# A change to a kernel

A Trainium2 kernel in Tile. Each change is traced through the code before it is run; then its result is given, and at the end why.

## The inputs

From the reference program:

~~~python
D_MODEL = 1024
BATCH = 1
SEQ = 256
DEPTH = 2
GRID_W = 64
CTX_LEN = 256
HEAD_DIM = 64
N_MIXERS = 4
GROUP_W = D_MODEL // N_MIXERS
HEADS = GROUP_W // HEAD_DIM
KV_HEADS_A = HEADS // 2
KV_HEADS_D = HEADS // 2
DIFF_DIM = HEAD_DIM // 2
WINDOW = 128
BLOCK_Q = 128
NA_ROWS = 8
NA_COLS = 16
ROPE_BASE = 10000.0
N_EXPERTS = 16
N_EXPERT_GROUPS = 4
EXPERTS_PER_GROUP = N_EXPERTS // N_EXPERT_GROUPS
TOP_K = 2
D_EXPERT = D_MODEL // 2
MOE_BLOCK = 256
ADA_CHUNKS = 6
EPS = 1e-6
NEG = -1e30
F32 = jnp.float32
COL_SIZES = (HEADS * HEAD_DIM, KV_HEADS_A * HEAD_DIM, KV_HEADS_A * HEAD_DIM,
             HEADS * HEAD_DIM, HEADS * HEAD_DIM, HEADS * HEAD_DIM,
             HEADS * 2 * DIFF_DIM, HEADS * 2 * DIFF_DIM, HEADS * HEAD_DIM,
             HEADS * HEAD_DIM, KV_HEADS_D * HEAD_DIM, KV_HEADS_D * HEAD_DIM)
D_IN = sum(COL_SIZES)
kernel_name = "hybrid_headgroup_diffusion_moe_trunk"
_drawn_inputs = setup_inputs
def setup_inputs(seed: int = 0) -> dict:
    key = jax.random.key(seed)
    ks = jax.random.split(key, 23)
    D = D_MODEL
    def nrm(k, shape, s):
        return jax.random.normal(k, shape, jnp.float32) * s
    def gain(k, shape):
        return 1.0 + 0.02 * jax.random.normal(k, shape, jnp.float32)
    return {
        "x": nrm(ks[0], (BATCH, SEQ, D), 1.0),
        "c": nrm(ks[1], (BATCH, D), 1.0),
        "ctx": nrm(ks[2], (BATCH, CTX_LEN, D), 1.0),
        "c_ctx": nrm(ks[3], (D,), 1.0),
        "ada_w": nrm(ks[4], (DEPTH, D, ADA_CHUNKS * D), 0.25 * D ** -0.5),
        "ada_b": nrm(ks[5], (DEPTH, ADA_CHUNKS * D), 0.02),
        "norm_mix_g": gain(ks[6], (DEPTH, D)),
        "norm_ffn_g": gain(ks[7], (DEPTH, D)),
        "w_in": nrm(ks[8], (DEPTH, D, D_IN), D ** -0.5),
        "qk_g_win": gain(ks[9], (DEPTH, 2, HEAD_DIM)),
        "qk_g_na": gain(ks[10], (DEPTH, 2, HEAD_DIM)),
        "qk_g_diff": gain(ks[11], (DEPTH, 2, DIFF_DIM)),
        "qk_g_gqa": gain(ks[12], (DEPTH, 2, HEAD_DIM)),
        "sink_win": nrm(ks[13], (DEPTH, HEADS), 0.5),
        "rpb_na": nrm(ks[14], (DEPTH, HEADS, 2 * NA_ROWS - 1, 2 * NA_COLS - 1), 0.1),
        "lambda_diff": nrm(ks[15], (DEPTH, 4, DIFF_DIM), 0.1),
        "out_gain": gain(ks[16], (DEPTH, D)),
        "w_out": nrm(ks[17], (DEPTH, D, D), D ** -0.5),
        "router_w": nrm(ks[18], (D, N_EXPERTS), D ** -0.5),
        "router_b": nrm(ks[19], (N_EXPERTS,), 0.01),
        "w_gate": nrm(ks[20], (DEPTH, N_EXPERTS, D, D_EXPERT), D ** -0.5),
        "w_up": nrm(ks[21], (DEPTH, N_EXPERTS, D, D_EXPERT), D ** -0.5),
        "w_down": nrm(ks[22], (DEPTH, N_EXPERTS, D_EXPERT, D), D_EXPERT ** -0.5),
    }
def setup_inputs(seed=0):
    import zlib
    import numpy as np
    out = dict(_drawn_inputs(seed))
    spreads = {}
    factors = {'norm_mix_g': 5.553,
     'norm_ffn_g': 3.436,
     'qk_g_win': 8.0,
     'qk_g_na': 8.0,
     'qk_g_diff': 8.0,
     'qk_g_gqa': 8.0,
     'sink_win': 8.0,
     'rpb_na': 6.792,
     'lambda_diff': 4.655,
     'out_gain': 8.0}
    for name, (base, spread) in spreads.items():
        noise = np.random.default_rng([zlib.crc32(name.encode()), seed]).standard_normal(out[name].shape)
        drawn = base * np.exp(spread * noise) if base else spread * noise
        out[name] = __import__('jax').numpy.asarray(drawn.astype(out[name].dtype))
    for name, factor in factors.items():
        out[name] = (out[name] * factor).astype(out[name].dtype)
    return out
~~~

## The kernel

This version passes the check below. Parts that the changes do not touch are left out, as marked.

~~~python
import math
from contextlib import ExitStack, nullcontext
import numpy as np
import concourse.bass as bass
import concourse.tile as tile
from concourse import mybir
from concourse.ap import dram_disjoint_views
from concourse.masks import make_identity
F32 = mybir.dt.float32
F32R = mybir.dt.float32r
F16 = mybir.dt.float16
BF16 = mybir.dt.bfloat16
I32 = mybir.dt.int32
AF = mybir.ActivationFunctionType
OP = mybir.AluOpType
AX = mybir.AxisListType
D = 1024
L = 2
# ... lines 19 to 21 left out
NE = 16
# ... lines 23 to 33 left out
RWN = 1176
# ... lines 35 to 41 left out
def body(tc, a, dbg=None):
    nc = tc.nc
    ctx = ExitStack()
    V, S, G, PE = nc.vector, nc.scalar, nc.gpsimd, nc.tensor
    def pool(name, bufs=1, space=None, stack=None, side=None):
        kw = {} if space is None else dict(space=space)
        if side is not None:
# ... lines 49 to 70 left out
    state = dict(emit=0, dma=None)
# ... lines 72 to 88 left out
    def stream(out, in_):
        with tc.issue_after(state["dma"]) if state["dma"] is not None else nullcontext():
            state["dma"] = nc.sync.dma_start(out, in_).ins
    def pump():
        while slots_free and state["emit"] < len(jobs):
            nm, view, src = jobs[state["emit"]]
# ... lines 95 to 100 left out
            tv = t.rearrange("p (k n) -> p k n", n=view)
            stream(tv, src.rearrange("(k p) n -> p k n", p=128))
            issued.append((nm, x, tv))
            state["emit"] += 1
# ... lines 105 to 128 left out
    for l in range(L):
# ... lines 130 to 135 left out
        for i, nm in enumerate(order):
# ... lines 137 to 143 left out
        for e in range(NE + 1):
            for hk in range(2):
                for nm in ("w_gate", "w_up"):
                    if e < NE:
# ... lines 148 to 166 left out
    V.tensor_scalar(e1, e1, 1.0, None, op0=OP.add)
# ... lines 168 to 170 left out
    def load_X(p, src, ts, dma):
        xx = p.tile([128, len(ts), D], F32, name=f"x{ts[0]}")
        for i, t in enumerate(ts):
# ... lines 174 to 178 left out
    identr = const.tile([128, 128], F32R, name="identr")
    V.tensor_copy(identr, ident)
    sel4 = const.tile([128, 16], F32, name="sel4")
    V.tensor_copy(sel4, ident[:, 0:16])
    for c in range(1, 4):
        V.tensor_add(sel4, sel4, ident[:, 32 * c:32 * c + 16])
    iot = const.tile([128, 128], F32, name="iot")
    G.iota(iot, pattern=[[1, 128]], base=0, channel_multiplier=0, allow_small_or_imprecise_dtypes=True)
    iot1 = const.tile([128, 128], F32, name="iot1")
    G.iota(iot1, pattern=[[1, 128]], base=1, channel_multiplier=0, allow_small_or_imprecise_dtypes=True)
    pcol = const.tile([128, 1], F32, name="pcol")
    G.iota(pcol, pattern=[[1, 1]], base=0, channel_multiplier=1, allow_small_or_imprecise_dtypes=True)
    mhalf = const.tile([128, 32], F32, name="mhalf")
    V.memset(mhalf, -0.5)
    def late_consts():
        C = {}
        C["upper"] = const.tile([128, 128], BF16, name="upper")
        V.tensor_scalar(C["upper"], iot, pcol, None, op0=OP.is_gt)
        C["ones_b"] = const.tile([128, 128], BF16, name="ones_b")
        V.memset(C["ones_b"], 1.0)
        C["ind2"] = const.tile([128, 2], F32, name="ind2")
        V.memset(C["ind2"], 0.0)
        for c in range(2):
            V.memset(C["ind2"][64 * c:64 * c + 64, c:c + 1], 1.0)
        C["sel"] = const.tile([128, 4, 128], F32, name="selm")
        C["selm"] = C["sel"][0:8]
        for i in range(4):
            for c in range(2):
                V.tensor_copy(C["selm"][:, i, 64 * c:64 * c + 64],
                              ident[0:8, 2 * i + c:2 * i + c + 1].to_broadcast([8, 64]))
        C["tri"] = tri.rearrange("p (t n) -> p t n", n=128)
        V.tensor_scalar(C["tri"][:, 0], iot, pcol, -NEG, op0=OP.is_gt, op1=OP.mult)
        V.tensor_scalar(C["tri"][:, 1], iot, pcol, -NEG, op0=OP.is_lt, op1=OP.mult)
        half = C["half"] = const.tile([128, 2], F32, name="half")
        V.tensor_scalar(half[:, 0:1], pcol, 64.0, None, op0=OP.is_ge)
        V.tensor_scalar(half[:, 1:2], pcol, 32.0, half[:, 0:1], op0=OP.is_ge, op1=OP.add)
        V.tensor_scalar(half[:, 1:2], pcol, 96.0, half[:, 1:2], op0=OP.is_ge, op1=OP.add)
        for nm, n, b in (("rep64", 64, 0), ("rep32", 32, 64)):
            C[nm] = const.tile([128, 128], F16, name=nm)
            V.memset(C[nm], 0.0)
            for c in range(128 // n):
                V.tensor_copy(C[nm][b:b + n, n * c:n * c + n], ident[b:b + n, b:b + n])
        C["offs"] = const.tile([128, 2], F32, name="offs")
        V.memset(C["offs"][:, 0:1], 1024.0)
        V.memset(C["offs"][:, 1:2], 2048.0)
# ... lines 224 to 230 stand in the diff
        C["tie"] = const.tile([128, 4, 4], F32, name="tie")
        V.memset(C["tie"], 0.0)
        for i in range(1, 4):
            V.memset(C["tie"][:, i, 0:i], -1.2e-38)
        C["rwp"] = rwp
        V.memset(C["rwp"], 0.0)
        V.tensor_copy(C["rwp"][:, :, 0:16], pkv("rw").rearrange("p (k e) -> p k e", e=16))
        return C
    def rsqrt(out, x, d, c=1.0):
        V.tensor_scalar(x, x, 1.0 / (d * c * c), EPS / (c * c), op0=OP.mult, op1=OP.add)
        state["pow"] = G.tensor_tensor(out, x, mhalf[:x.shape[0], :x.shape[1]], op=OP.pow).ins
    modT = [const.tile([128, 2, 32], F32, name=f"modT{l}") for l in range(L)]
    amd = dram.tile([32, 512], F32, name="amd")
    acur = {}
    def ada_step(scr):
        l, cg, k = ada_run.pop(0)
        if k == 0:
            acur["p"] = psum("ada")
            ab = acur["b"] = scr.tile([128, 512], F32, name="abr")
            G.memset(ab, 0.0)
            for s in range(2):
                nc.scalar.dma_start(ab[s:128:32], a["ada_b"][l, 2048 * cg:2048 * cg + 2048].rearrange("(c n) -> c n", c=4))
        pa, ab = acur["p"], acur["b"]
        w = next_w(f"ada{l}{cg}")
        for c in range(4):
            PE.matmul(pa[32 * c:32 * c + 32], lhsT=sc[:, k], rhs=w[:, 0, 512 * c:512 * c + 512],
                      start=k == 0, stop=k == 7)
        done_w()
        if k < 7:
            return
        V.tensor_add(ab, pa, ab)
        if cg:
            for s in range(2):
                r0 = ((l * 2 + cg - 1) * 2 + s) * 4
                nc.scalar.dma_start(amd[r0:r0 + 4], ab[s:128:32])
        pt = psum("tr").rearrange("p (q n) -> p q n", n=128)
        for q in range(4):
            PE.transpose(pt[:, q], ab[:, 128 * q:128 * q + 128], ident)
        c0, c1, d0 = ((0, 4, 0), (2, 4, 16), (0, 2, 24))[cg]
        for s in range(2):
            V.tensor_copy(modT[l][:, s, d0:d0 + 4 * (c1 - c0)].rearrange("p (c q) -> p c q", q=4),
                          pt[:, :, 32 * c0 + s:32 * c1:32].rearrange("p q c -> p c q"))
    def ada_block(j, scr):
        pa = psum(("ada", "o")[j % 2])
        with tc.high_priority(200):
# ... lines 276 to 316 left out
    def lambdas(l):
# ... lines 318 to 324 left out
        V.tensor_scalar(lamt[:, 3:4], lamt[:, 2:3], lam_init, -1.0, op0=OP.add, op1=OP.mult)
# ... lines 326 to 332 left out
    def make_hT(l, hTh, hTl, scr, ready):
        gs = small.tile([128, 2, 8], F32, name="gs", bufs=1)
        for s in range(2):
            xns = []
            for t in (2 * s, 2 * s + 1):
# ... lines 338 to 340 left out
                V.tensor_scalar(xn, X[t], r, None, op0=OP.mult)
                xns.append(xn)
            V.scalar_tensor_tensor(gs[:, s], modT[l][:, s, 8:16], 1.0, pkv("nmg")[:, 8 * l:8 * l + 8],
                                   op0=OP.add, op1=OP.mult)
# ... lines 345 to 379 left out
    def products(acc, hT, wp, t, ks, first=True, last=True):
        hh, hl = hT
        c = slice(128 * t, 128 * t + 128)
        for k in ks:
            for i, (lh, rh) in enumerate(((hh, 0), (hl, 0), (hh, 1))):
                PE.matmul(acc, lhsT=lh[:, k, c], rhs=wp[k // 2][:, rh, k % 2], start=first and k == 0 and i == 0,
                          stop=last and k == 7 and i == 2)
    def begin(hT, scr, ws):
# ... lines 388 to 390 left out
        def norm(t):
            r = stat(t, scr)
            xn = scr.tile([128, D], F32, name="xn", bufs=4)
            V.tensor_scalar(xn, X[t], r, None, op0=OP.mult)
# ... lines 395 to 399 left out
        for kp in range(4):
# ... lines 401 to 405 left out
            V.scalar_tensor_tensor(gs[:, :, o], modT[0][:, :, 8 + 2 * kp:10 + 2 * kp], 1.0,
                                   pkv("nmg")[:, o].unsqueeze(1).to_broadcast([128, 2, 2]), op0=OP.add, op1=OP.mult)
# ... lines 408 to 423 left out
        stream(rw, bass.AP(tensor=a["rows"].tensor, offset=a["rows"].offset, ap=[[0, 128], [1, RWN]]))
        stream(cn, a["cn"])
        return {nm: accs}
    class Mixer:
# ... lines 428 to 432 left out
        def project(self, nm, tiles, done):
            l = self.l
            begun = self.begun.pop(nm, None)
            if begun is None:
# ... lines 437 to 439 left out
            for i, t in enumerate(tiles):
                if begun is None:
# ... lines 442 to 447 left out
                if later is not None:
# ... lines 449 to 454 left out
        def heads(self, nm, g, nh, d, rope, isq, v=None):
# ... lines 456 to 463 left out
            def done(t, acc):
# ... lines 465 to 470 left out
                if v is not None:
# ... lines 472 to 474 left out
                with prefer(self.l, -150, -100):
# ... lines 476 to 488 left out
                    V.scalar_tensor_tensor(u3, u3, -1.0 if isq else 1.0, r.unsqueeze(2).to_broadcast([128, nh, d]),
                                           op0=OP.mult, op1=OP.mult)
# ... lines 491 to 533 left out
        def scores(self, key, unit_q, units_k, t, k0):
            s = psum("S")
            n = len(units_k)
            for i, uk in enumerate(units_k):
# ... lines 538 to 546 left out
        def soft(self, s, t, k0, key, h, z, scale=-1.0):
# ... lines 548 to 552 left out
            if key == "B" and lat:
# ... lines 554 to 556 left out
                V.scalar_tensor_tensor(b3, b3, -1.0, cn[:, 384:448].unsqueeze(1).to_broadcast([128, 4, 64]),
                                       op0=OP.mult, op1=OP.add)
# ... lines 559 to 561 left out
            if key == "A":
                sk = rwv("sink")[:, 4 * self.l + h:4 * self.l + h + 1]
                V.tensor_scalar(nm[:, 1:2], sk, -1.0, nm_, op0=OP.mult, op1=OP.min)
                nm_ = nm[:, 1:2]
            if scale != -1.0:
                V.tensor_scalar(nm[:, 1:2], nm_, -scale, None, op0=OP.mult)
# ... lines 568 to 574 left out
        def attend(self, key, st):
# ... lines 576 to 584 left out
            for j in range(2):
                PTs = [self.sm.tile([128, 4, 256], F32, name="PT", bufs=self.nPT) for _ in range(2)]
                for tt in range(2):
                    for c in range(2):
# ... lines 589 to 595 left out
                        else:
# ... lines 597 to 601 left out
                            V.scalar_tensor_tensor(lr[:, 1:2], lr[:, 1:2], z, lamt[:, 3:4], op0=OP.mult, op1=OP.mult)
                            V.scalar_tensor_tensor(p[:, k0:512], p2[:, k0:512], lr[:, 1:2], p[:, k0:512],
                                                   op0=OP.mult, op1=OP.add)
# ... lines 605 to 646 left out
            for j in range(2):
                V.scalar_tensor_tensor(y[:, j], oT[:, 256 * j:256 * j + 256],
                                       pkv("og")[:, 8 * l + c0 + j:8 * l + c0 + j + 1],
                                       rb[:, 256 * j:256 * j + 256], op0=OP.mult, op1=OP.mult)
        def out_pass(self, keys, w, ts, gate, scr, eng):
            for t in ts:
                for h in range(2):
                    acc = psum("mm")
                    kk = [(key, i) for key in keys for i in range(2)]
                    for n, (key, i) in enumerate(kk):
                        PE.matmul(acc, lhsT=self.yT[key][:, t // 2, i, 128 * (t % 2):128 * (t % 2) + 128],
                                  rhs=w[key][:, i, 512 * h:512 * h + 512], start=n == 0, stop=n == len(kk) - 1)
                    z = scr.tile([128, 512], F32, name="z", bufs=2)
                    V.tensor_mul(z, acc, gate[t // 2][:, 512 * h:512 * h + 512])
                    x = X[t][:, 512 * h:512 * h + 512]
                    eng.tensor_add(x, x, z)
                yield t
    h2d = [dram.tile([512 - 256 * l, D], F32, name=f"h2d{l}") for l in range(L)]
    yd = [dram.tile([1024 - 512 * l, D], F32, name=f"yd{l}") for l in range(L)]
    x1d = dram.tile([256, D], F32, name="x1d")
    class Moe:
        def __init__(self, l, tiles, pers, scr):
            self.l, self.tiles, self.scr = l, tiles, scr
            nt = self.nt = len(tiles)
            CAP = self.CAP = CAPS[l]
            self.posm = pers.tile([128, nt, NE], F32, name="posm")
            self.mx = pers.tile([128, 2], F32, name="mx")
            self.mxi = pers.tile([1, 1], I32, name="mxi")
            self.persistent(pers)
            self.score = scr.tile([128, nt, 16], F32, name="score")
            ns = nt // 2
            self.gs = pers.tile([128, ns, 8], F32, name="gs")
            self.rwm, self.cb = [], scr.tile([128, ns, 16], F32, name="cb")
            for s in range(ns):
                V.scalar_tensor_tensor(self.gs[:, s], modT[l][:, s, 24:32], 1.0, pkv("nfg")[:, 8 * l:8 * l + 8],
                                       op0=OP.add, op1=OP.mult)
                rwm = scr.tile([128, 8, 32], F32, name=f"rwm{s}")
                V.tensor_mul(rwm, C["rwp"], self.gs[:, s].unsqueeze(2).to_broadcast([128, 8, 32]))
                self.rwm.append(rwm)
                pc = psum("S")
                for k in range(8):
                    PE.matmul(pc[:16, 0:1], lhsT=C["rwp"][:, k, 0:16], rhs=modT[l][:, s, 16 + k:17 + k],
                              start=k == 0, stop=k == 7)
                cc = scr.tile([16, 128], F32, name="cc")
                V.tensor_copy(cc, pc[:16, 0:1].to_broadcast([16, 128]))
                pb = psum("S")
                PE.matmul(pb[:, 0:16], lhsT=cc, rhs=ident[0:16, 0:16], start=True, stop=True)
                V.tensor_copy(self.cb[:, s], pb[:, 0:16])
        def persistent(self, pers):
            nt, CAP = self.nt, self.CAP
            self.wts = pers.tile([128, nt, 2], F32, name="wts")
            self.idx_g = pers.tile([CAP, NE], I32, name="idxg")
            self.idx64 = pers.tile([128, NE], I32, name="idx64")
# ... lines 700 to 707 stand in the diff
            nc.scalar.dma_start(nfg, bass.AP(tensor=a["norm_ffn_g"].tensor, offset=a["norm_ffn_g"].offset + l * D,
                                             ap=[[0, 128], [1, D]]))
            for s in range(2):
                gb = self.gb[s] = scr.tile([128, D], F32, name=f"gb{s}")
                sb = self.sb[s] = scr.tile([128, D], F32, name=f"sb{s}")
                bcast(sb, l, s, 3)
                bcast(gb, l, s, 4)
                V.scalar_tensor_tensor(gb, gb, 1.0, nfg, op0=OP.add, op1=OP.mult)
        def keep(self, i, t, r):
            h2 = self.scr.tile([128, D], F32, name="h2", bufs=3)
            nc.scalar.activation(h2, X[t], AF.Copy, scale=r)
            G.tensor_tensor(h2, h2, self.gb[t // 2], op=OP.mult)
            G.tensor_tensor(h2, h2, self.sb[t // 2], op=OP.add)
            nc.sync.dma_start(h2d[self.l][128 * i:128 * i + 128], h2)
        def token_tile(self, t):
            l, scr, i = self.l, self.scr, self.tiles.index(t)
            s = t // 2
            r = stat(t, scr)
            xT = scr.tile([128, 8, 128], F32, name="h2T", bufs=1)
            for hk in range(2):
                pt = psum("tr").rearrange("p (q n) -> p q n", n=128)
                for k in range(4):
                    PE.transpose(pt[:, k], X[t][:, 512 * hk + 128 * k:512 * hk + 128 * k + 128], ident)
                evac(xT[:, 4 * hk:4 * hk + 4], pt, every=2)
            pl = psum("S")[:, 0:128]
            for j in range(2):
                for c in range(4):
                    PE.matmul(pl[32 * c:32 * c + 32], lhsT=self.rwm[s][:, 2 * c + j], rhs=xT[:, 2 * c + j],
                              start=j == 0, stop=j == 1)
            lg = scr.tile([128, 128], F32, name="lg", bufs=2)
            S.activation(lg, pl, AF.Copy)
            plt = psum("S")[:, 0:16]
            PE.matmul(plt, lhsT=lg, rhs=sel4, start=True, stop=True)
            V.scalar_tensor_tensor(self.score[:, i], plt, r, self.cb[:, s], op0=OP.mult, op1=OP.add)
            S.activation(self.score[:, i], self.score[:, i], AF.Exp, scale=-1.0)
            self.keep(i, t, r)
        def route(self):
            l, scr, nt, CAP = self.l, self.scr, self.nt, self.CAP
            n16 = 16 * nt
            posm, score = self.posm, self.score
            sf = score.rearrange("p t e -> p (t e)")
            V.tensor_scalar(sf, sf, 1.0, None, op0=OP.add)
            V.reciprocal(sf, sf)
            sel = scr.tile([128, nt, 16], F32, name="sel")
            V.tensor_add(sel, score, rwv("rb").unsqueeze(1).to_broadcast([128, nt, 16]))
            def rank(src, g, nm):
                d = scr.tile([128, 512], F32, name="z", bufs=2)[:, :nt * g * 16].rearrange("p (n i j) -> p n i j", i=4, j=4)
                V.tensor_sub(d, src.unsqueeze(2).to_broadcast([128, nt * g, 4, 4]),
                             src.unsqueeze(3).to_broadcast([128, nt * g, 4, 4]))
                V.tensor_tensor(d, d, C["tie"].unsqueeze(1).to_broadcast([128, nt * g, 4, 4]), op=OP.is_gt)
                rk = scr.tile([128, nt * g, 4], F32, name="r" + nm)
                V.tensor_reduce(rk, d, axis=AX.X, op=OP.add)
                return rk
            sel4 = sel.rearrange("p t (g x) -> p (t g) x", x=4)
            rk = rank(sel4, 4, "e")
            V.scalar_tensor_tensor(sel4, rk, 2.0, sel4, op0=OP.is_lt, op1=OP.mult)
            gsc = scr.tile([128, nt * 4], F32, name="gsc")
            V.tensor_reduce(gsc, sel4, axis=AX.X, op=OP.add)
            gr = rank(gsc.rearrange("p (t g) -> p t g", g=4), 1, "g").rearrange("p t g -> p (t g)")
            V.tensor_scalar(gr, gr, 0.0, None, op0=OP.is_equal)
            grb = gr.unsqueeze(2).to_broadcast([128, nt * 4, 4])
            Mb = scr.tile([128, nt, 16], BF16, name="Mb")
            M = scr.tile([128, nt, 16], F32, name="M")
            oh = scr.tile([128, 2, nt, 16], F32, name="oh")
            for o in (Mb, M):
                V.scalar_tensor_tensor(o.rearrange("p t (g x) -> p (t g) x", x=4), rk, 2.0, grb, op0=OP.is_lt, op1=OP.mult)
            if CAP > 64:
                m4, o4 = (o.rearrange("p t (g x) -> p (t g) x", x=4) for o in (M, oh[:, 1]))
                V.memset(o4[:, :, 0], 0.0)
                V.tensor_mul(o4[:, :, 1], m4[:, :, 0], m4[:, :, 1])
                V.tensor_tensor(o4[:, :, 2], m4[:, :, 2], m4[:, :, 3], op=OP.is_gt)
                V.tensor_copy(o4[:, :, 3], m4[:, :, 3])
                V.tensor_sub(oh[:, 0], M, oh[:, 1])
            pp = psum("S")
            for i in range(nt + 1):
                for j in range(min(i + 1, nt)):
                    PE.matmul(pp[:, 16 * i:16 * i + 16], lhsT=C["upper"] if i == j else C["ones_b"], rhs=Mb[:, j],
                              start=j == 0, stop=j == min(i, nt - 1))
            V.scalar_tensor_tensor(posm, pp[:, :n16].rearrange("p (t e) -> p t e", e=16), 1.0, M, op0=OP.add, op1=OP.mult)
            self.tables(oh, M, pp)
        def tables(self, oh, M, pp):
            nt, scr, score, idv = self.nt, self.scr, self.score, self.idv
# ... lines 790 to 796 stand in the diff
            def rest():
                V.tensor_mul(wv, oh, score.unsqueeze(1).to_broadcast([128, 2, nt, 16]))
                V.tensor_reduce(w2, wv, axis=AX.X, op=OP.add)
                V.tensor_add(wsum, w2[:, 0], w2[:, 1])
                V.reciprocal(wsum, wsum)
                V.tensor_mul(self.wts.rearrange("p t k -> p k t"), w2, wsum.unsqueeze(1).to_broadcast([128, 2, nt]))
                V.tensor_reduce(self.mx[:, 0:1], pp[:, n16:n16 + 16], axis=AX.X, op=OP.max)
                V.tensor_copy(self.mxi, self.mx[0:1, 0:1])
            self.rest = rest
        def slot_batch(self, e0, n):
            nt, CAP, scr = self.nt, self.CAP, self.p2
            c4 = slice(e0, e0 + n)
            pi = psum("o")
            for ee in range(n):
                self.slots(CAP, lambda i: self.posm[:, i, e0 + ee:e0 + ee + 1], lambda i: self.idv[:, i, e0 + ee],
                           pi[:CAP, 2 * ee:2 * ee + 2], scr)
            V.tensor_scalar(self.idx_g[:, c4], pi[:CAP, 0:2 * n:2], 1024.0, None, op0=OP.add)
            dd = scr.tile([128, 8], F16, name="dd", bufs=2)
            V.tensor_scalar(dd[:CAP, :n], pi[:CAP, 1:2 * n:2], 2048.0, None, op0=OP.add)
            pr = psum("S")
            PE.matmul(pr[:, 0:n], lhsT=C["rep64"][:CAP], rhs=dd[:CAP, :n], start=True, stop=True)
            V.tensor_scalar(self.idx64[:, c4], pr[:, 0:n], 2.0, C["half"][:, 0:1], op0=OP.mult, op1=OP.add)
            if CAP > 64:
# ... lines 820 to 826 stand in the diff
            self.gsl = []
            for i in range(2):
                gt = t4k.tile([128, D], F32, name="t4k", bufs=4)
                G.memset(gt, 0.0)
                self.gsl.append(gt)
                self.gather(gt[:self.CAP], self.idx_g[:, i:i + 1])
        def slots(self, n, pos_ap, idv_ap, p_i, scr):
            nt = self.nt
            for i in range(nt):
                o_ = scr.tile([128, 128], F16, name="ohs", bufs=4)
                V.tensor_scalar(o_[:, :n], iot1[:, :n], pos_ap(i), None, op0=OP.is_equal)
                PE.matmul(p_i, lhsT=o_[:, :n], rhs=idv_ap(i), start=i == 0, stop=i == nt - 1)
        def gather(self, gt, ix):
            G.indirect_dma_start(out=gt, out_offset=None, in_=h2d[self.l][:, :],
# ... lines 841 to 850 stand in the diff
                pt = psum("tr").rearrange("p (q n) -> p q n", n=128)
                for k in range(4):
                    PE.transpose(pt[:, k, :n], gt[:n, 512 * hk + 128 * k:512 * hk + 128 * k + 128], ident[:n, :n])
                evac(xT[:, 4 * hk:4 * hk + 4], pt[:, :, :n], every=2)
            return xT
        def tokens(self, e):
            xT = self.to_xT(self.gsl[e % 2], self.CAP)
            if e == 0:
                self.slot_batch(2, 2)
            if e + 2 < NE:
                self.gather(self.gsl[e % 2][:self.CAP], self.idx_g[:, e + 2:e + 3])
            return xT
        def first(self, e, between=None):
            l, CAP = self.l, self.CAP
            xT = self.xt.pop(e)
            pa = psum("mm")
            pb = psum(("ada", "o")[e % 2]) if CAP > 64 else None
            for hk in range(2):
                w = [next_w(f"e{l}"), next_w(f"e{l}")]
                for k in range(4):
                    for c in range(2):
                        PE.matmul(pa[64 * c:64 * c + 64], lhsT=xT[:, 4 * hk + k, 0:64], rhs=w[c][:, k],
                                  start=hk == 0 and k == 0, stop=hk == 1 and k == 3)
                if CAP > 64:
                    for k in range(4):
                        for c in range(4):
                            PE.matmul(pb[32 * c:32 * c + 32, 0:256], lhsT=xT[:, 4 * hk + k, 64:96],
                                      rhs=w[c // 2][:, k, 256 * (c % 2):256 * (c % 2) + 256],
                                      start=hk == 0 and k == 0, stop=hk == 1 and k == 3)
                done_w(2)
                if hk == 0 and between is not None:
                    between()
            return pa, pb
        def tk(self):
            t = t4k.tile([128, D], F32, name="t4k", bufs=4)
            self.sg2 = t[64:128, 0:256]
            return t[0:64, 0:512], t[0:64, 512:1024]
        def wide(self):
            t = t4k.tile([128, D], F32, name="t4k", bufs=4)
            return t[:, 0:512], t[:, 512:1024]
        def hidden(self, pa, pb):
            p2 = self.p2
            sg, h = self.tk()
            S.activation(sg, pa[0:64], AF.Silu)
            V.tensor_mul(h, sg, pa[64:128])
            pt = psum("tr").rearrange("p (q n) -> p q n", n=64)
            n = 4
            for k in range(4):
                PE.transpose(pt[:, k], h[:, 128 * k:128 * k + 128], ident[0:64, 0:64])
            if pb is not None:
                h2 = p2.tile([64, 256], F32, name="hh2", bufs=2)
                S.activation(self.sg2, pb[0:64, 0:256], AF.Silu)
                V.tensor_mul(h2, self.sg2, pb[64:128, 0:256])
                for k in range(2):
                    PE.transpose(pt[:, 4 + k], h2[:, 128 * k:128 * k + 128], ident[0:64, 0:64])
                n = 6
            hT = p2.tile([128, 8 if self.CAP > 64 else 4, 64], F32, name="hT", bufs=2 if self.CAP > 64 else 1)
            S.activation(hT[:, :n], pt[:, :n], AF.Copy)
            self.hT = hT
        def second(self, e):
            l, hT = self.l, self.hT
            py = psum("S")
            py2 = psum("S") if self.CAP > 64 else None
            for hf in range(2):
                wd = next_w(f"e{l}")
                for g in range(2):
                    f = 2 * hf + g
                    for c in range(2):
                        PE.matmul(py[64 * c:64 * c + 64], lhsT=hT[:, f], rhs=wd[:, g, 512 * c:512 * c + 512],
                                  start=f == 0, stop=f == 3)
                if py2 is not None:
                    for g in range(2):
                        f = 2 * hf + g
                        for c in range(4):
                            PE.matmul(py2[32 * c:32 * c + 32, 0:256],
                                      lhsT=hT[:, 4 + f % 2, 32 * (f // 2):32 * (f // 2) + 32],
                                      rhs=wd[:, g, 256 * c:256 * c + 256], start=f == 0, stop=f == 3)
                done_w()
            self.store(e, py, py2)
        def gates(self, e):
            g = self.p2.tile([128, 768], F32, name="gsel", bufs=2)
            for i, h in ((0, slice(0, 512)), (1, slice(512, 768)))[:2 if self.CAP > 64 else 1]:
                S.activation(g[:, h], self.g5[1][:, h], AF.Copy, scale=self.isl[:, i, 1, e:e + 1])
                V.scalar_tensor_tensor(g[:, h], self.g5[0][:, h], self.isl[:, i, 0, e:e + 1], g[:, h],
                                       op0=OP.mult, op1=OP.add)
            return g
        def store(self, e, py, py2):
            p2 = self.p2
            g = self.gates(e)
            y = p2.tile([128, 512], F32, name="y", bufs=2)
            V.tensor_mul(y, py, g[:, 0:512])
# ... lines 942 to 949 stand in the diff
            self.fetch(0)
            p = self.first(0, lambda: self.fetch(1))
            for e in range(NE):
                if e % 4 == 0 and e + 4 < NE:
                    self.slot_batch(e + 4, 4)
                q = self.next(e, p)
                self.second(e)
# ... lines 957 to 963 stand in the diff
                self.xt[e] = self.tokens(e)
        def next(self, e, p):
            def between():
                self.hidden(*p)
                self.fetch(e + 2)
            if e + 1 < NE:
                return self.first(e + 1, between)
            self.hidden(*p)
        def overflow(self):
            l, nt, CAP, p2 = self.l, self.nt, self.CAP, self.p2
            state["dma"] = None
            v = nc.values_load(self.mxi[:1, :1], min_val=0, max_val=512)
            with tc.If(v > CAP):
                ecol = p2.tile([128, 1], F32, name="ecol")
                V.memset(ecol, 0.0)
                with tc.For_i(0, NE, 1) as ei:
                    eq = p2.tile([128, 16], F32, name="eq")
                    V.tensor_scalar(eq, iot[:, 0:16], ecol, None, op0=OP.is_equal)
                    V.tensor_scalar(ecol, ecol, 1.0, None, op0=OP.add)
                    pe_ = p2.tile([128, nt, 16], F32, name="pe_")
                    eqb = eq.unsqueeze(1).to_broadcast([128, nt, 16])
                    V.tensor_mul(pe_, self.posm, eqb)
                    pos = p2.tile([128, nt], F32, name="pos")
                    V.tensor_reduce(pos, pe_, axis=AX.X, op=OP.add)
                    idc = p2.tile([128, nt, 2], F16, name="idc")
                    for k in range(2):
                        V.tensor_mul(pe_, self.idv[:, :, :, k], eqb)
                        idf = p2.tile([128, nt], F32, name="idf")
                        V.tensor_reduce(idf, pe_, axis=AX.X, op=OP.add)
                        V.tensor_copy(idc[:, :, k], idf)
                    for b in range(-(-(128 * nt - CAP) // 128)):
                        posb = p2.tile([128, nt], F32, name="posb")
                        V.tensor_scalar(posb, pos, -float(CAP + 128 * b), None, op0=OP.add)
                        pi = psum("o")
                        self.slots(128, lambda i: posb[:, i:i + 1], lambda i: idc[:, i], pi[:, 0:2], p2)
                        ix = p2.tile([128, 2], I32, name="ix")
                        V.tensor_add(ix, pi[:, 0:2], C["offs"])
                        self.gather(self.gsl[0], ix[:, 0:1])
                        y = self.general(ei, self.to_xT(self.gsl[0], 128))
# ... lines 1003 to 1009 stand in the diff
                                r = mod_row(l, s, 5) + c
                                nc.sync.dma_start(g, amd[r:r + 1].to_broadcast([128, 512]))
                                if s:
                                    V.scalar_tensor_tensor(z, g, ms, z, op0=OP.mult, op1=OP.add)
                                else:
                                    V.tensor_scalar(z, g, ms, None, op0=OP.mult)
                            V.tensor_mul(y[:, h], y[:, h], z)
                        self.scatter(ix[:, 1:2], y, 1)
        def general(self, ei, xT):
            l, p2 = self.l, self.p2
            pgs = []
            for nm in ("w_gate", "w_up"):
                pg = psum("mm")
                for k in range(8):
                    wk = p2.tile([128, 1, 512], F32, name="wk", bufs=2)
                    nc.sync.dma_start(wk, a[nm][l, bass.ds(ei, 1), 128 * k:128 * k + 128].rearrange("e p n -> p e n"))
                    PE.matmul(pg, lhsT=xT[:, k], rhs=wk[:, 0], start=k == 0, stop=k == 7)
                pgs.append(pg)
            sg, h = self.wide()
            S.activation(sg, pgs[0], AF.Silu)
            V.tensor_mul(h, sg, pgs[1])
            pt = psum("tr").rearrange("p (q n) -> p q n", n=128)
            for k in range(4):
                PE.transpose(pt[:, k], h[:, 128 * k:128 * k + 128], ident)
            hT = p2.tile([128, 4, 128], F32, name="hT", bufs=2)
            S.activation(hT, pt, AF.Copy)
            y = p2.tile([128, D], F32, name="yo")
            for hf in range(2):
                py = psum("S")
                for f in range(4):
                    wk = p2.tile([128, 1, 512], F32, name="wk", bufs=2)
                    nc.sync.dma_start(wk, a["w_down"][l, bass.ds(ei, 1), 128 * f:128 * f + 128,
                                                      512 * hf:512 * hf + 512].rearrange("e p n -> p e n"))
# ... lines 1043 to 1051 stand in the diff
                yy[0] = self.early[t]
# ... lines 1053 to 1060 stand in the diff
    class MoeOnChip(Moe):
        def persistent(self, pers):
            self.tw = pers.tile([128, self.nt, NE, 2], F32, name="tw")
            self.ms = pers.tile([128, self.nt, NE], F32, name="ms")
            self.cnt = pers.tile([128, NE], F32, name="cnt")
            self.wsum = pers.tile([128, self.nt], F32, name="wsum")
            self.h2s = {}
        def keep(self, i, t, r):
            hi, lo = self.h2s[i] = [t4k.tile([128, D], F32R, name="t4k", bufs=4) for _ in range(2)]
            S.activation(hi, X[t], AF.Copy, scale=r)
            if i == 0:
                V.scalar_tensor_tensor(lo, X[t], r, hi.bitcast(F32), op0=OP.mult, op1=OP.subtract)
                return
            for c in range(2):
                h = slice(512 * c, 512 * c + 512)
                z = self.scr.tile([128, 512], F32, name="zn", bufs=2)
                G.tensor_scalar(z, X[t][:, h], r, None, op0=OP.mult)
                G.tensor_sub(lo[:, h], z, hi[:, h].bitcast(F32))
        def modulated(self, xT, px, d):
            sc, sh = self.gs[:, 0, d:d + 1], modT[self.l][:, 0, 16 + d:17 + d]
            if d % 2:
                V.tensor_scalar(xT, px, sc, sh, op0=OP.mult, op1=OP.add)
            else:
                S.activation(xT, px, AF.Identity, bias=sh, scale=sc)
        def tables(self, oh, M, pp):
            nt, scr, tw = self.nt, self.scr, self.tw
            n16 = 16 * nt
            ms, wsum = self.ms, self.wsum
            for t in range(nt):
                G.tensor_scalar(tw[:, t, :, 0], iot[:, 0:16], 0.0, C["tok"][:, t:t + 1], op0=OP.mult, op1=OP.add)
            V.tensor_mul(ms, M, self.score)
            V.tensor_copy(self.cnt, pp[:, n16:n16 + 16])
            def rest():
                V.tensor_reduce(wsum, ms, axis=AX.X, op=OP.add)
                V.reciprocal(wsum, wsum)
                V.tensor_mul(tw[:, :, :, 1], ms, wsum.unsqueeze(2).to_broadcast([128, nt, 16]))
                V.tensor_reduce(self.mx[:, 0:1], self.cnt, axis=AX.X, op=OP.max)
                V.tensor_copy(self.mxi, self.mx[0:1, 0:1])
            self.rest = rest
        def batch(self, e0):
            p2, nt, n = self.p2, self.nt, 4
            OH = []
            for t in range(nt):
                o = p2.tile([128, n, 2, 64], F32R, name=f"OH{t}")
                V.tensor_tensor(o, iot1[:, 0:64].unsqueeze(1).unsqueeze(1).to_broadcast([128, n, 2, 64]),
                                self.posm[:, t, e0:e0 + n].unsqueeze(2).unsqueeze(3).to_broadcast([128, n, 2, 64]),
# ... lines 1107 to 1121 left out
            self.OH, self.last = OH, mm.ins
# ... lines 1123 to 1141 left out
        def store(self, e, py, py2):
# ... lines 1143 to 1149 left out
            V.scalar_tensor_tensor(y, py, sw[:, 1:2], self.gate, op0=OP.mult, op1=OP.mult)
# ... lines 1151 to 1154 left out
            def add():
                for t in range(nt):
                    for c in range(2):
                        PE.matmul(self.acc[t, c], lhsT=oT[:, t], rhs=ys[:, c], start=False, stop=e == NE - 1)
            self.todo.append(add)
        def experts(self, p2):
# ... lines 1161 to 1167 left out
            with tc.issue_after(self.last):
# ... lines 1169 to 1173 left out
            for e in range(NE):
                q = self.next(e, p)
                if e % 4 == 2 and e + 2 < NE:
# ... lines 1177 to 1180 left out
                if e % 4 == 2 and e + 2 < NE:
# ... lines 1182 to 1199 left out
        def overflow(self):
            nt, CAP, p2 = self.nt, self.CAP, self.p2
            state["dma"] = None
            v = nc.values_load(self.mxi[:1, :1], min_val=0, max_val=512)
            with tc.If(v > CAP):
                ecol = p2.tile([128, 1], F32, name="ecol")
                V.memset(ecol, 0.0)
                with tc.For_i(0, NE, 1) as ei:
# ... lines 1208 to 1213 left out
                    for k, src in enumerate((self.posm, self.tw[:, :, :, 1])):
                        V.tensor_mul(pe_, src, eqb)
                        V.tensor_reduce(pos[:, :, k], pe_, axis=AX.X, op=OP.add)
                    for b in range(-(-(128 * nt - CAP) // 128)):
# ... lines 1218 to 1232 left out
                        for t in range(nt):
                            V.tensor_scalar(OH[t], OH[t], pos[:, t, 1:2], None, op0=OP.mult)
# ... lines 1235 to 1251 left out
    C = {}
    for l in range(L):
# ... lines 1254 to 1286 left out
        for g, g1 in zip(GROUPS, GROUPS[1:]):
            m.chunks(g)
            with tc.issue_after(state["pow"]):
# ... lines 1290 to 1295 left out
        dma = stream if NC[l] else nc.scalar.dma_start
# ... lines 1297 to 1383 left out
def _layout(i):
# ... lines 1385 to 1398 left out
    rows = np.zeros((RWN,), np.float32)
    for l in range(2):
        rows[448 * l:448 * l + 448] = np.concatenate([
            g["qk_g_win"][l].ravel(), g["qk_g_gqa"][l].ravel(), g["qk_g_diff"][l].ravel(), g["qk_g_na"][l].ravel()])
    rows[896:904] = g["sink_win"].ravel()
    rows[904:920] = g["router_b"]
    rows[920:1176] = g["lambda_diff"].ravel()
    o["rows"] = rows
# ... lines 1407 to 1434 left out
_NAMES = ["xc", "pk", "rows", "cn", "rpbt", "ada_w", "ada_b", "w_in", "w_out", "norm_ffn_g", "w_gate", "w_up", "w_down"]
# ... lines 1436 to 1451 left out
~~~

## The check

Each version is built for the chip and then run in the instruction-level simulator with its race detector on. The run must end, and the outputs must be finite and agree with the reference within bounds. A version can fail by a data race, a semaphore race, a deadlock, NaN or inf, wrong values, a read of memory that it has not written, or a refusal by the build. The simulator fills memory that was never written with NaN and refuses most reads of bytes that still belong to an earlier tile. Tile gives a tile its slot at its first write; tiles of one tag take their slots in the order in which the code first writes them, while other ready work may be reordered; a deadlock over slots is found when the kernel is built.

## Change 1, to the kernel above

~~~diff
--- before.py
+++ after.py
@@ -224,7 +224,7 @@
         C["tid"] = const.tile([128, 4, 2], F32, name="tid")
         for t in range(4):
             V.tensor_scalar(C["tid"][:, t, 0:1], pcol, 128.0 * t - 1024.0, None, op0=OP.add)
-            V.tensor_scalar(C["tid"][:, t, 1:2], C["tid"][:, t, 0:1], 256.0 * (t // 2) - 1024.0, None, op0=OP.add)
+            V.tensor_scalar(C["tid"][:, t, 1:2], C["tid"][:, t, 0:1], 768.0 * (1 - t // 2) - 1024.0, None, op0=OP.add)
         C["tok"] = const.tile([128, 2], F32, name="tok")
         for t in range(2):
             V.tensor_scalar(C["tok"][:, t:t + 1], pcol, 128.0 * t, None, op0=OP.add)
@@ -700,8 +700,7 @@
             self.idx32 = pers.tile([128, NE], I32, name="idx32") if CAP > 64 else None
             self.idv = pers.tile([128, nt, NE, 2], F16, name="idv")
             self.isl = pers.tile([128, 2, 2, NE], F32, name="isl")
-            self.ydv = dram_disjoint_views(yd[self.l][:, :], 2 * NE + 1)
-            self.ydr = self.ydv[2 * NE]
+            self.ydv = dram_disjoint_views(yd[self.l][:, :], 2 * NE)
             self.gb, self.sb = {}, {}
             l, scr = self.l, self.scr
             nfg = scr.tile([128, D], F32, name="h2", bufs=3)
@@ -790,7 +789,7 @@
             n16 = 16 * nt
             tb = C["tid"][:, 0:nt].unsqueeze(2).to_broadcast([128, nt, 16, 2])
             V.tensor_copy(idv[:, :, :, 0], tb[:, :, :, 0])
-            V.scalar_tensor_tensor(idv[:, :, :, 1], oh[:, 1], 256.0, tb[:, :, :, 1], op0=OP.mult, op1=OP.add)
+            V.scalar_tensor_tensor(idv[:, :, :, 1], oh[:, 1], -256.0, tb[:, :, :, 1], op0=OP.mult, op1=OP.add)
             wv = scr.tile([128, 2, nt, 16], F32, name="wv")
             w2 = scr.tile([128, 2, nt], F32, name="w2")
             wsum = scr.tile([128, nt], F32, name="wsum")
@@ -820,7 +819,7 @@
                 PE.matmul(pr[:, 8:8 + n], lhsT=C["rep32"][:CAP], rhs=dd[:CAP, :n], start=True, stop=True)
                 V.tensor_scalar(self.idx32[:, c4], pr[:, 8:8 + n], 4.0, C["half"][:, 1:2], op0=OP.mult, op1=OP.add)
             for i in range(2 if CAP > 64 else 1):
-                for s, op in enumerate((OP.is_lt, OP.is_ge)):
+                for s, op in enumerate((OP.is_ge, OP.is_lt)):
                     V.tensor_scalar(self.isl[:, i, s, c4], pr[:, 8 * i:8 * i + n], 512.0, None, op0=op)
         def start(self):
             self.slot_batch(0, 2)
@@ -841,10 +840,12 @@
                                  in_offset=bass.IndirectOffsetOnAxis(ap=ix, axis=0),
                                  bounds_check=128 * self.nt - 1, oob_is_err=False)
         def scatter(self, ix, y, parts, view=None):
-            yo = yd[self.l] if view is None else self.ydv[view]
+            yo, n = (yd[self.l] if view is None else self.ydv[view]), 256 * self.nt
+            if view is not None and view >= 2 * NE - 2:
+                yo, n = yo[:768], 768
             G.indirect_dma_start(out=yo.rearrange("r (h n) -> (r h) n", h=parts),
                                  out_offset=bass.IndirectOffsetOnAxis(ap=ix, axis=0),
-                                 in_=y, in_offset=None, bounds_check=256 * self.nt * parts - 1, oob_is_err=False)
+                                 in_=y, in_offset=None, bounds_check=n * parts - 1, oob_is_err=False)
         def to_xT(self, gt, n):
             xT = self.p2.tile([128, 8, 128], F32, name="xT", bufs=2)[:, :, :n]
             for hk in range(2):
@@ -942,8 +943,8 @@
             self.scatter(self.idx64[:, e:e + 1], y, 2, 2 * e)
             if py2 is not None:
                 y2 = p2.tile([128, 256], F32, name="y2", bufs=2)
-                V.tensor_mul(y2, py2[:, 0:256], g[:, 512:768])
-                self.scatter(self.idx32[:, e:e + 1], y2, 4, None if e == NE - 2 else 2 * e + 1)
+                state["y"] = V.tensor_mul(y2, py2[:, 0:256], g[:, 512:768]).ins
+                self.scatter(self.idx32[:, e:e + 1], y2, 4, 2 * e + 1)
         def experts(self, p2):
             self.p2, self.xt = p2, {}
             self.start()
@@ -957,7 +958,7 @@
                 if e == NE - 2:
                     self.early = {t: t4k.tile([128, D], F32, name="t4k", bufs=4) for t in range(2)}
                     for t in range(2):
-                        nc.sync.dma_start(self.early[t], self.rows(self.ydr, t, 0))
+                        nc.sync.dma_start(self.early[t], self.rows(t, 0))
                 p = q
         def fetch(self, e):
             if e < NE:
@@ -1003,7 +1004,7 @@
                         for c in range(2):
                             h = slice(512 * c, 512 * c + 512)
                             z = p2.tile([128, 512], F32, name="y", bufs=2)
-                            for s, op in enumerate((OP.is_lt, OP.is_ge)):
+                            for s, op in enumerate((OP.is_ge, OP.is_lt)):
                                 ms = p2.tile([128, 1], F32, name="ms")
                                 V.tensor_scalar(ms, ix[:, 1:2], 512.0, None, op0=op)
                                 g = p2.tile([128, 512], F32, name="wk", bufs=2)
@@ -1043,9 +1044,9 @@
                     PE.matmul(py, lhsT=hT[:, f], rhs=wk[:, 0], start=f == 0, stop=f == 3)
                 V.tensor_copy(y[:, 512 * hf:512 * hf + 512], py)
             return y
-        def rows(self, y, t, k):
-            r = 512 * (t // 2) + 256 * k + 128 * (t % 2)
-            return y[r:r + 128]
+        def rows(self, t, k):
+            r = 512 * (1 - t // 2) + 256 * (1 - k) + 128 * (t % 2)
+            return yd[self.l][r:r + 128]
         def combine(self, t, scr):
             yy = {}
             if t in self.early:
@@ -1053,8 +1054,9 @@
             for k in range(2):
                 if k not in yy:
                     yy[k] = scr.tile([128, D], F32, name="yy", bufs=6)
-                    stream(yy[k], self.rows(yd[self.l], t, k))
+                    stream(yy[k], self.rows(t, k))
             for k in range(2):
+              with tc.issue_after(state["y"]):
                 V.scalar_tensor_tensor(X[t], yy[k], self.wts[:, t, k:k + 1], X[t], op0=OP.mult, op1=OP.add)
             if t < 2:
                 nc.sync.dma_start(x1d[128 * t:128 * t + 128], X[t])
~~~

### Trace

1. The diff, hunk by hunk.
- `C["tid"]` column 1: new row base per token tile.
- `persistent`: 32 disjoint views of `yd`, and `self.ydr` is dropped.
- `tables`: the coefficient of `oh[:, 1]` goes from 256 to -256.
- `slot_batch`: comparison ops for `isl` are swapped.
- `scatter`: views 30 and 31 are cut to `[:768]`, with a matching bound.
- `store`: `state["y"]` is set; the narrow scatter always uses view `2 * e + 1`.
- `experts`: the early read goes through `rows(t, 0)` on the base tensor.
- `overflow`: comparison ops are swapped.
- `rows`: new formula, base tensor only.
- `combine`: vector instructions sit inside `tc.issue_after(state["y"])`.

2. Row numbers, writer side. Column 0 is p + 128t - 1024. Column 1 adds `768.0 * (1 - t // 2) - 1024.0`. For t=0 it is p + 768 - 2048, for t=1 p + 896 - 2048, for t=2 p + 256 - 2048, for t=3 p + 384 - 2048. Choice k=1 subtracts 256. After the 2048 is added back, t=0 lands at 768+p (k=0) or 512+p (k=1), and t=1 at 896+p or 640+p. t=2 gives 256+p or p, and t=3 gives 384+p or 128+p. Reader side: `512 * (1 - t // 2) + 256 * (1 - k) + 128 * (t % 2)` gives 768, 512 for t=0; 896, 640 for t=1; 256, 0 for t=2; 384, 128 for t=3. All eight agree and tile 0..1023 once.

3. Does F16 still hold the numbers? `idv` and `dd` are F16. The values used lie from -2048 (t=2, k=1, p=0) to -1025 (t=1, k=0, p=127). Integers up to 2048 in magnitude are exact in fp16. `dd` holds 0..1023, or 2048 for an empty slot. Closed.

4. Empty slots. The one-hot is zero, so `pi` is 0 and `dd` is 2048. `idx64` is 4096 or 4097, above 2047 and above 1535; `idx32` is at least 8192, above 4095 and 3071. `oob_is_err=False` skips them. Their `isl` now picks s=0 instead of s=1, on rows that are never written out. Both `g5` entries are multiplied in `gates` whatever `isl` holds, so no new read arises.

5. Segment test. Tokens of tiles 0 and 1 now hold rows 512..1023, so s=0 must be `is_ge` and s=1 `is_lt`. `enumerate((OP.is_ge, OP.is_lt))` does that, and the overflow block does the same on `ix[:, 1:2]`. Both compare the row before it is multiplied by 2 or 4: `pr` holds `dd` replicated, and `ix` adds `C["offs"]` only. Closed.

6. Is the bound of 768 right for views 30 and 31? These are e=15. In `route`, `o4[:, :, 3]` is a copy of `m4[:, :, 3]`, so expert 3 of a group, when chosen, is always k=1. Expert 15 is expert 3 of group 3. Its rows are 512..767 for tiles 0 and 1 and 0..255 for tiles 2 and 3, all below 768. Largest `idx64` is 2·767+1 = 1535, equal to 768·2-1. Largest `idx32` is 4·767+3 = 3071, equal to 768·4-1. Nothing valid is dropped. `yo[:768]` starts at offset 0, so the indirect offset still counts from row 0. For e=14, views 28 and 29 are below 30 and keep all 1024 rows, which expert 14 needs since it can be k=0 when paired with 15.

7. Is the early read complete? It reads rows 768..1023 after `second(14)`. These are k=0 rows of tiles 0 and 1, whose expert is the lower of the pair, at most 14. All such scatters are traced earlier, through views 0..29.
Who orders them? Formerly the unviewed scatter at e=14 gathered the older views, then the read used `ydr`. Now the read names `yd[self.l][r:r + 128]`, the base tensor. Base-tensor accesses are tracked against views: the old `combine` read e=15's rows from the base, with views 30 and 31 having written them after the unviewed scatter at e=14. Views 0..29 span 768..1023, so the read has an overlap edge to each. This needs the builder to track every view's write, not just the newest; the final read of both views 30 and 31 in the old code already needed that.

8. Can e=15's scatters race with the early read? Their output access pattern ends at row 768 and the read begins at 768, so there is no shared byte. Slicing a view was done before by `rows(self.ydr, ...)`, so the form is legal. `combine`'s later reads of rows 0..767 come from the base and overlap views 30 and 31.

9. Do narrow and wide scatters collide among themselves? Each (token, k) has its own row and one expert slot, so actual rows are distinct. The narrow scatter at e=14 moves from the base to view 29, count `2 * NE` = 32, indices 0..31 valid. Unordered scatters of distinct rows raise no hazard; the Trainium skill's DMA page warns only about repeated or same-byte writes.

10. `overflow` scatter has `view=None`: n = 256·4 = 1024, parts 1, bound 1023, as before. It overlaps all views and the early read, so it is ordered behind them. It would not refresh `self.early`; that gap precedes the change and matters only when a count exceeds CAP. The early rows and their contents are the same tokens as before, so no new exposure appears.

11. `state["y"]`: set at `py2 is not None`. `combine` in the shown class belongs to the wide-capacity layer: `yd` with 1024 rows, `CAP > 64`. Construction calls are left out. `MoeOnChip` overrides `store` and `tables` and never creates `ydv`, so it does not use this path's scatter. `.ins` on a returned compute instruction is already used by `rsqrt`.

12. Can the new NoSync edge close a cycle? The last `state["y"]` is the `y2` product of e=15. It needs `py2`, `gsel`, a `y2` slot and nothing from `combine`. Slot check on `t4k`, 4 bufs: `gsl[0]` (kept for overflow), two `early` tiles and the `tk()` tile of `hidden(15)` make 4. `gsl[1]` had its last read in `tokens(15)`. So `hidden(15)` gets a slot without an `early` release. The overflow's `wide()` can take the slot that `tk` releases, and those of the two `early` tiles once `combine`'s k=0 instructions for t=0 and t=1, which need nothing from `overflow`, have read them. No cycle.

13. The edge reaches across `tc.If` if `combine` follows overflow, whose call site is left out. `overflow` sets `state["dma"] = None` before its own `If`, which leaves a doubt: does the builder refuse an edge from behind a conditional to an instruction before it? Both instructions are on the vector queue and the edge points backwards in traced order, so it asks for nothing unsatisfiable. The printed lines show no refusal, and this remains the unsettled residue.

14. Both `combine` instructions keep X[t] ordering by data, and the odd indentation of the `with` nests consistently under the `for`.

15. Weighing. Address maps, bounds, segment masks and fp16 range all agree by count. The riskiest new access is the early base read of rows 768..1023 beside e=15's scatters; `yo, n = yo[:768], 768` closes it, with `o4[:, :, 3]` making the cut lossless. A smaller doubt is the edge over the conditional. The forecast is that the version passes.

Verdict before the run: it passes the check (chance of passing: 85 in 100).

### Result

The version passed the check.

## Why change 1 passed

A near version produced NaN or inf:

~~~text
NonfiniteError: yd0_108 has 131072 nan elements, 100%
~~~

From that version to this one:

~~~diff
--- before.py
+++ after.py
@@ -225,5 +225,5 @@
         for t in range(4):
             V.tensor_scalar(C["tid"][:, t, 0:1], pcol, 128.0 * t - 1024.0, None, op0=OP.add)
-            V.tensor_scalar(C["tid"][:, t, 1:2], C["tid"][:, t, 0:1], 256.0 * (3 - 4 * (t // 2)) - 1024.0, None, op0=OP.add)
+            V.tensor_scalar(C["tid"][:, t, 1:2], C["tid"][:, t, 0:1], 768.0 * (1 - t // 2) - 1024.0, None, op0=OP.add)
         C["tok"] = const.tile([128, 2], F32, name="tok")
         for t in range(2):
~~~

The easiest break is between the row each choice is scattered to and the row `rows` reads. `768.0 * (1 - t // 2) - 1024.0` adds 768 for t = 0, 1 and 0 for t = 2, 3, before the common -1024. With the 2048 restored, k = 0 rows start at 768, 896, 256, 384, and `oh[:, 1], -256.0` moves k = 1 to 512, 640, 0, 128. `512 * (1 - t // 2) + 256 * (1 - k) + 128 * (t % 2)` gives the same eight starts.

The near version's `256.0 * (3 - 4 * (t // 2))` also adds 768 for t = 0, 1, but -256 for t = 2, 3. Its k = 0 rows for those tiles start at 0 and 128. Its k = 1 rows start at -256 and -128, below the tensor; what the run did with such indices is not printed. Nothing targets rows 256 to 511, yet `combine` reads 256 and 384 for k = 0. Each read is 128 rows of 1024, which is 131072 elements, the message's count, all NaN in `yd0_108`. The message does not say which tile; likely t = 2 or t = 3. The deciding rule comes from the check: DRAM never written holds NaN. The matching of rows comes from the code.

On a chip. No chip run of this version is shown, and a pass in the simulator leaves that open.

The trace in hindsight. The forecast was right. Step 2 decided it: its eight writer starts and eight reader starts recount correctly and cover 0 to 1023 once, which is exactly what the near version breaks. Step 15 ranked the early read as riskiest, while the near fault lay in the address map that step 2 had closed. The pass settles two doors for the checker: the base-tensor read being ordered behind views 0 to 29 in step 7, and the `state["y"]` edge being accepted in step 13. Steps 11 and 13 leaned on left-out construction and call sites. Step 10's stale `self.early` after an overflow predates the change and also stands in the passing version; no run shows it.

To carry over. When a change renumbers rows in a scratch DRAM tensor, tabulate the scattered start for every tile and choice against the reader's formula, and confirm that each row read has a writer and no start is negative.
